# A change to a kernel

A Trainium2 kernel in Tile. Each change is traced through the code before it is run; then its result is given, and at the end why.

## The inputs

From the reference program:

~~~python
D_MODEL = 1024
BATCH = 1
SEQ = 1024
DEPTH = 1
HEAD_DIM = 64
NSA_HEADS = 8
NSA_KV_HEADS = 2
SWA_HEADS = 8
SWA_KV_HEADS = 2
CMP_BLOCK = 32
CMP_STRIDE = 16
CMP_HIDDEN = 256
SLC_BLOCK = 64
N_SELECT = 16
NSA_WINDOW = 512
SWA_WINDOW = 128
Q_BLOCK = 128
RMS_EPS = 1e-6
NEG = -1e30
BIG = 1e30
NSA_WIDTH = NSA_HEADS * HEAD_DIM
SWA_WIDTH = SWA_HEADS * HEAD_DIM
KV_NSA = NSA_KV_HEADS * HEAD_DIM
KV_SWA = SWA_KV_HEADS * HEAD_DIM
SPLIT_SIZES = (NSA_WIDTH, 2 * KV_NSA, 2 * KV_NSA, 2 * KV_NSA, 3 * NSA_HEADS, NSA_WIDTH,
               SWA_WIDTH, 2 * KV_SWA, SWA_WIDTH, 2 * D_MODEL)
D_IN = sum(SPLIT_SIZES)
kernel_name = 'hybrid_nsa_swa_sink_gated_block'
_drawn_inputs = setup_inputs
def setup_inputs(seed: int = 0) -> dict:
    key = jax.random.key(seed)
    ks = jax.random.split(key, 20)
    D, L, dh = D_MODEL, DEPTH, HEAD_DIM
    nrm = lambda k, shape, fan: jax.random.normal(k, shape, jnp.float32) * (fan ** -0.5)
    return {
        'x': jax.random.normal(ks[0], (BATCH, SEQ, D), jnp.float32),
        'c': jax.random.normal(ks[1], (BATCH, D), jnp.float32),
        'w_ada': nrm(ks[2], (L, D, 3 * D), D) * 0.5,
        'b_ada': 0.01 * jax.random.normal(ks[3], (L, 3 * D), jnp.float32),
        'g_pre': 1.0 + 0.05 * jax.random.normal(ks[4], (L, D), jnp.float32),
        'g_post': 1.0 + 0.05 * jax.random.normal(ks[5], (L, D), jnp.float32),
        'w_in': nrm(ks[6], (L, D, D_IN), D),
        'pe_cmp_k': 0.02 * jax.random.normal(ks[7], (L, CMP_BLOCK, dh), jnp.float32),
        'pe_cmp_v': 0.02 * jax.random.normal(ks[8], (L, CMP_BLOCK, dh), jnp.float32),
        'w_cmp_k1': nrm(ks[9], (L, CMP_BLOCK * dh, CMP_HIDDEN), CMP_BLOCK * dh),
        'w_cmp_k2': nrm(ks[10], (L, CMP_HIDDEN, dh), CMP_HIDDEN),
        'w_cmp_v1': nrm(ks[11], (L, CMP_BLOCK * dh, CMP_HIDDEN), CMP_BLOCK * dh),
        'w_cmp_v2': nrm(ks[12], (L, CMP_HIDDEN, dh), CMP_HIDDEN),
        'w_o_nsa': nrm(ks[13], (L, NSA_WIDTH, D), NSA_WIDTH),
        'w_o_swa': nrm(ks[14], (L, SWA_WIDTH, D), SWA_WIDTH),
        'w_out': nrm(ks[15], (L, D, D), D),
        'sinks': jax.random.normal(ks[16], (L, SWA_HEADS), jnp.float32),
    }
def setup_inputs(seed=0):
    import zlib
    import numpy as np
    out = dict(_drawn_inputs(seed))
    spreads = {}
    factors = {'b_ada': 4.259, 'pe_cmp_k': 64.0, 'pe_cmp_v': 8.0}
    for name, (base, spread) in spreads.items():
        noise = np.random.default_rng([zlib.crc32(name.encode()), seed]).standard_normal(out[name].shape)
        drawn = base * np.exp(spread * noise) if base else spread * noise
        out[name] = __import__('jax').numpy.asarray(drawn.astype(out[name].dtype))
    for name, factor in factors.items():
        out[name] = (out[name] * factor).astype(out[name].dtype)
    return out
~~~

## The kernel

This version passes the check below. Parts that the changes do not touch are left out, as marked.

~~~python
from contextlib import ExitStack
import concourse.bass as bass
import concourse.tile as tile
from concourse import mybir
from concourse.masks import make_identity
F32 = mybir.dt.float32
F32R = mybir.dt.float32r
AF = mybir.ActivationFunctionType
ALU = mybir.AluOpType
PSUM = bass.MemoryType.PSUM
DRAM = bass.MemoryType.DRAM
P = 128
D = 1024
S = 1024
HS = 512
KC = D // P
NT = S // P
EPS = 1e-6
LATE = (0.5, 0.5)
LAG = 4
WARM = (7, 6, 3, 1, 1)
WBUFS = 6
AHEAD = 3
PRIO = 1500
BIGF = 3.0e38
OFF_QA, OFF_KC, OFF_VC, OFF_KS, OFF_VS, OFF_KW, OFF_VW = 0, 512, 640, 768, 896, 1024, 1152
OFF_GN, OFF_ZA, OFF_QB, OFF_KB, OFF_VB, OFF_ZB, OFF_MG = 1280, 1304, 1816, 2328, 2456, 2584, 3096
def w_blocks():
    names, cols = [], []
    def add(name, pieces):
        names.append(name)
        cols.append(pieces)
    add("KB", [(OFF_KB, 128)])
    add("KCR", [(OFF_KC, 128)])
    add("VCR", [(OFF_VC, 128)])
    for g in range(2):
        for p in range(2):
            add(f"QB{g}{p}", [(OFF_QB + (2 * g + p) * 128, 128)])
    for g in range(2):
        for p in range(2):
            add(f"QA{g}{p}", [(OFF_QA + (2 * g + p) * 128, 128)])
        add(f"KA{g}", [(OFF_KS + 64 * g, 64), (OFF_KW + 64 * g, 64)])
    for k in range(4):
        add(f"ZA{k}", [(OFF_ZA + k * 128, 128)])
    for k in range(4):
        add(f"ZB{k}", [(OFF_ZB + k * 128, 128)])
    for m in range(8):
        add(f"MA{m}", [(OFF_MG + m * 128, 128)])
        add(f"MB{m}", [(OFF_MG + 1024 + m * 128, 128)])
    return names, cols
W_NAMES, W_COLS = w_blocks()
PAIRS = [("ZA0", "ZA1"), ("ZA2", "ZA3")] + [(f"MA{2 * m}", f"MA{2 * m + 1}") for m in range(4)] + [(f"MB{m + 4}", f"MB{m}") for m in range(4)]
NP = len(PAIRS)
# ... lines 54 to 59 stand in the diff
def hybrid_kernel(tc, io, out):
    nc = tc.nc
    es = ExitStack()
    main = es.enter_context(tc.tile_pool(name="main", bufs=1))
    wp = es.enter_context(tc.tile_pool(name="wp", bufs=2))
    sm = es.enter_context(tc.tile_pool(name="sm", bufs=1, side="right"))
    dram = es.enter_context(tc.tile_pool(name="dram", bufs=1, space=DRAM))
    ps = es.enter_context(tc.tile_pool(name="ps", bufs=1, space=PSUM))
    BANKS = {"s": 3, "pt": 2, "pv": 1, "pj": 2}
    def bank(tag):
        return ps.tile([P, 512], F32, tag=tag, name=f"b_{tag}", bufs=BANKS[tag])
    last = {}
    def chain(tag, ins):
        if tag in last and last[tag].ins.engine == ins.ins.engine:
            tc.add_manual_dep(
                ins.ins, last[tag].ins.name,
                mybir.DependencyInfo(mybir.DependencyClass.NoSync, mybir.DependencyReason.DATA), reason=tag)
        last[tag] = ins
    marks = []
    hold = [None]
    ended = []
    done = [0.0]
    owed = []
    def mark(ins, columns):
        for o in [o for o in owed if o[0] <= done[0]]:
            after(ins, o[1])
            owed.remove(o)
        marks.append((done[0], ins))
        done[0] += columns / 2400
    def held(at):
        return next((ins for d, ins in reversed(marks) if d <= at), marks[0][1])
    def after(ins, other):
        tc.add_manual_dep(
            ins.ins, other.ins.name,
            mybir.DependencyInfo(mybir.DependencyClass.NoSync, mybir.DependencyReason.DATA), reason="pace")
    cyc = [0]
    def anybank():
        order = ["s", "pt", "pj", "s", "pv", "pt", "s", "pj"]
        cyc[0] += 1
        return bank(order[cyc[0] % 8])
    main.tile([P, 96], F32, name="pad")
    ident = main.tile([P, P], F32, name="ident")
    make_identity(nc, ident)
    ones = main.tile([P, P], F32, name="ones")
    nc.vector.memset(ones, 1.0)
    neg1 = sm.tile([P, 1], F32, name="neg1")
    nc.vector.memset(neg1, -0.5)
    smalls = sm.tile([P, 64], F32, name="smalls")
    nc.scalar.dma_start(smalls, io["smalls"])
    g_pre, b_sh, b_sc, b_gt = (smalls[:, 8 * k : 8 * k + 8] for k in range(4))
    g_post = smalls[:, 32:40]
    nsink = sm.tile([P, 8], F32, name="nsink")
    nc.vector.tensor_scalar(nsink, smalls[:, 40:48], -1.0, None, ALU.mult)
    cvalid = smalls[:, 48:49]
    mod = sm.tile([P, 24], F32, name="mod")
    amod = sm.tile([P, 8], F32, name="amod")
    gates = sm.tile([P, NT, 3, 2, 4], F32, name="gates")
    hh = [[main.tile([P, HS], F32R, name=f"hh{k}", tag=f"hh{k}_{n}") for n in range(2)] for k in range(KC)]
    hl = [[main.tile([P, HS], F32R, name=f"hl{k}", tag=f"hl{k}_{n}") for n in range(2)] for k in range(KC)]
    o_dram = [dram.tile([P, S], F32, name=f"od{k}", tag=f"od{k}") for k in range(8)]
    KH = KC // 2
    s_dram = [{n: dram.tile([P, KH, P], F32, name=f"s{n}{p}", tag=f"s{n}{p}") for n in ("S1", "S2", "S3", "S4")}
              for p in range(NP)]
    x_dram, u_dram, e_dram = ([dram.tile([P, HS], F32, name=f"{n}d{p}", tag=f"{n}d{p}") for p in range(NP)]
# ... lines 124 to 129 left out
    def raw_half(src, shape=(P, KH, P)):
        raw = wp.tile(shape, F32, name="wraw", tag="wraw", bufs=3)
        chain("wraw", nc.sync.dma_start(raw, src))
        return raw, shape
    cast_count = [0]
    def split_half(raw, shape, low=None):
        wh = wp.tile(shape, F32R, name="wh", tag="wh", bufs=WBUFS)
        wl = wp.tile(shape, F32R, name="wl", tag="wl", bufs=WBUFS)
        if low is None and hold[0] is None and not ended:
            cast_count[0] += 1
            if cast_count[0] < 3:
                after(ins := nc.vector.tensor_copy(wh, raw), last["dve"])
                last["cast"] = ins
            else:
                after(ins := nc.scalar.copy(wh, raw), last["act"])
# ... lines 145 to 147 left out
        if low is None:
# ... lines 149 to 153 left out
    def load_half(src, shape=(P, KH, P), low=None):
        return split_half(*raw_half(src, shape), low=low)
    def load_block_raw(name):
        src = io["w_blk"][W_IDX[name]]
        return [raw_half(src[:, KH * j : KH * j + KH, :]) for j in range(2)]
    def load_block(name, low=None):
        return [split_half(*raw, low=low) for raw in load_block_raw(name)]
    def proj_half(w, half, get, between=None):
        t = get()
        for kc in range(KC):
            mid = between() if between and kc == 2 else None
            if mid:
                after(mid, ins)
            wh, wl = (x[:, kc % KH, :] for x in w[kc // KH])
            ins = nc.tensor.matmul(t, lhsT=wh, rhs=hh[kc][half], start=(kc == 0), stop=False)
            if mid:
                after(ins, mid)
            if kc == 0:
                chain("pj", ins)
                if hold[0] is not None:
                    after(ins, hold[0])
# ... lines 175 to 181 left out
    def v_products(half, k, i, t, w):
        sl = slice(i * P, i * P + P)
# ... lines 184 to 194 left out
    def in_turn(products, between=(), at=2):
        for n in range(3):
            if n == at:
# ... lines 198 to 217 left out
    def form_gates(half):
        ge = gates[:, 4 * half : 4 * half + 4].rearrange("p i b g r -> p (i b g r)")
        after(nc.scalar.activation(ge, ge, AF.Exp, scale=-1.0), last["act"])
# ... lines 221 to 231 left out
    with tc.tile_pool(name="pro", bufs=1, reuse_waits="tile") as pro:
        def load(tile, src):
            chain("ld", nc.sync.dma_start(tile, src))
# ... lines 235 to 254 left out
        def keep_warm(n):
            for _ in range(n):
# ... lines 257 to 259 left out
        def adapt_high(half, k, src, t):
            sc, sh = (amod if half == 0 else mod[:, 8:])[:, k : k + 1], mod[:, k : k + 1]
            act(nc.scalar.activation(hh[k][half], src, AF.Identity, bias=sh, scale=sc))
            act(nc.scalar.activation(t, src, AF.Identity, bias=sh, scale=sc))
# ... lines 264 to 275 left out
        was = [new_wa() for _ in range(4)]
        rows = [pro.tile([P, D], F32, name="xr", tag="xr", bufs=4) for _ in range(4)]
        raws = [pro.tile([P, 408 + 384], F32, name="wfr", tag="wfr", bufs=2) for _ in range(2)]
# ... lines 279 to 286 left out
        def load_ada(blk):
# ... lines 288 to 290 left out
            for n in range(parts):
                ns = slice(n * D // parts, (n + 1) * D // parts)
# ... lines 293 to 305 left out
        with tc.high_priority():
# ... lines 307 to 341 left out
            for n in range(2):
                ns = slice(n * HS, n * HS + HS)
# ... lines 344 to 375 left out
        src = io["w_blk"][W_IDX["VCR"]]
        raw_v, xn = [], []
        for j in range(2):
            raw_v.append(raw_half(src[:, KH * j : KH * j + KH, :]))
# ... lines 380 to 408 left out
        sp = bank("s")
        tk = proj_half(wk, 0, lambda: bank("pv"))
        tv = proj_half(wv, 0, lambda: bank("pt"), lambda: nc.tensor.matmul(sp, lhsT=ones, rhs=dg, start=True, stop=True))
        rstd = pro.tile([P, HS], F32, name="rstd", tag="rstd", bufs=1)
        act(nc.scalar.copy(rstd, sp))
# ... lines 414 to 425 left out
            adapt_low(1, k, xs1[k])
    kq = attn_es.enter_context(tc.tile_pool(name="kq", bufs=1, reuse_waits="tile"))
    vc2 = kq.tile([P, 2, 2, 2, 64], F32R, name="vc2")
    Q = {}
    K = {}
    def q_block(mixer, g, p, half, w, t=None, act=lambda i: i, dve=lambda i: i):
        if t is None:
            t = proj_half(w, half, lambda: bank("pj"))
        for r in range(2):
            h = 4 * g + 2 * p + r
            qs = -(2.0 ** (h + 1)) / 8.0
            q = kq.tile([P, HS], F32R, name="q", tag="q", bufs=8)
            src = t[64 * r : 64 * r + 64, :]
            hi, lo = q[64 * r : 64 * r + 64, :], q[64 - 64 * r : 128 - 64 * r, :]
            chain("q", act(nc.scalar.mul(hi, src, qs)))
            dve(nc.vector.scalar_tensor_tensor(lo, src, qs, hi.bitcast(F32), ALU.mult, ALU.subtract))
            Q[(mixer, h, half)] = q
    def k_block(keys, half, w, t=None, act=lambda i: i, dve=lambda i: i):
        if t is None:
            t = proj_half(w, half, lambda: bank("pj"))
        for r in range(2):
            src = t[64 * r : 64 * r + 64, :]
            pre, tag, bufs = (P, "kts", 8) if keys[r][0] == "slc" or half else (0, "kt", 6)
            khp = kq.tile([P, pre + HS], F32R, name="kh", tag=tag, bufs=bufs)
            klp = kq.tile([P, pre + HS], F32R, name="kl", tag=tag, bufs=bufs)
            kh, kl = khp[:, pre:], klp[:, pre:]
            hi, lo = kh[64 * r : 64 * r + 64, :], kl[64 * r : 64 * r + 64, :]
            chain(tag, act(nc.scalar.copy(hi, src)))
            if pre and keys[r][0] != "slc":
                before = K[(keys[r], 0)]
                for to, was in zip((khp, klp), before):
                    after(nc.sync.dma_start(to[:, :P].bitcast(F32), was[:, HS - P :].bitcast(F32)), last["pj"])
            elif pre:
                nc.scalar.copy(khp[:, pre - 64 : pre], kc2[:, 0, keys[r][1], :].bitcast(F32))
                nc.scalar.copy(klp[:, pre - 64 : pre], kc2[:, 1, keys[r][1], :].bitcast(F32))
            dve(nc.vector.tensor_tensor(lo, src, hi.bitcast(F32), ALU.subtract))
            o0, o1 = 64 - 64 * r, 128 - 64 * r
            nc.sync.dma_start(kh[o0:o1, :].bitcast(F32), hi.bitcast(F32))
            nc.sync.dma_start(kl[o0:o1, :].bitcast(F32), lo.bitcast(F32))
            K[(keys[r], half)] = (khp, klp)
    def q_fills(mixer, g, half):
        return [lambda p=p: q_block(mixer, g, p, half, load_block(f"Q{mixer}{g}{p}")) for p in range(2)]
    def k_fills(mixer, g, half):
        if mixer == "B":
            return [lambda: k_block([("swa", 0), ("swa", 1)], half, load_block("KB"))]
        return [lambda: k_block([("slc", g), ("win", g)], half, load_block(f"KA{g}"))]
    z_count = [0]
    def z_out(name, half, t):
        if half == 0:
            spilled[name] = dram.tile([P, S], F32, name=f"sp_{name}", tag=f"sp_{name}")
        z_count[0] += 1
        if hold[0] is None and z_count[0] % 3:
            sp = kq.tile([P, HS], F32, name="sp", tag="kt", bufs=6)
        else:
            sp = kq.tile([P, HS], F32, name="sp", tag="sp", bufs=1)
        nc.scalar.activation(sp, t, AF.Tanh, scale=0.5)
        nc.vector.scalar_tensor_tensor(sp, sp, 1.0, t, ALU.add, ALU.mult)
        nc.sync.dma_start(spilled[name][:, half * HS : half * HS + HS], sp)
    def store(dst, tile):
        nc.sync.dma_start(dst, tile)
    def half_of(name, half):
# ... lines 487 to 518 stand in the diff
    def raw_half_product(p, j, w, get, between=None):
        t = get()
        for kc in range(KH):
            hi, lo = hh[KH * j + kc][0], hl[KH * j + kc][0]
            ins = nc.tensor.matmul(t, lhsT=w[0][:, kc, :], rhs=hi, start=(kc == 0), stop=False)
            if kc == 0:
                chain("pj", ins)
                if hold[0] is not None:
                    after(ins, hold[0])
                if between:
                    between(ins)
            nc.tensor.matmul(t, lhsT=w[0][:, kc, :], rhs=lo, start=False, stop=False)
            ins = nc.tensor.matmul(t, lhsT=w[1][:, kc, :], rhs=hi, start=False, stop=(kc == KH - 1))
        return t, ins
    def z_steps(names, pairs):
        def in_turn_with(ins):
            for earlier in ("mlp", "z"):
                if earlier in last:
                    after(ins, last[earlier])
        blocks = names + [PAIRS[p][0] for p in pairs]
        w = load_block(blocks[0])
        for n, name in enumerate(names):
            for half in range(2):
                t = bank(("s", "pj")[z_count[0] % 2])
                for kc in range(KC):
                    wh, wl = (x[:, kc % KH, :] for x in w[kc // KH])
                    ins = nc.tensor.matmul(t, lhsT=wh, rhs=hh[kc][half], start=(kc == 0), stop=False)
                    if kc == 0:
                        chain("pj", ins)
                    if kc in (0, 4):
                        in_turn_with(ins)
                    nc.tensor.matmul(t, lhsT=wh, rhs=hl[kc][half], start=False, stop=False)
                    ins = nc.tensor.matmul(t, lhsT=wl, rhs=hh[kc][half], start=False, stop=(kc == KC - 1))
                    if kc == 3:
                        yield ins
                last["z"] = ins
                z_out(name, half, t)
                if half == 0 and n + 1 < len(blocks):
                    following = load_block(blocks[n + 1])
                yield ins
            w = following
        for n, p in enumerate(pairs):
            ends = raw_ends(p)
            if len(names) + n + 1 < len(blocks):
                following = load_block(blocks[len(names) + n + 1])
            for j in range(2):
                t, ins = raw_half_product(p, j, w[j], lambda: bank(("s", "pj")[j]), in_turn_with)
                last["z"] = ins
                ends[j](t)
                yield ins
            w = following
    spilled = {}
    vb = [bank("s") for _ in range(3)]
    for k in range(KC):
        in_turn([v_products(1, k, i, vb[i], vw_all[k]) for i in range(3)])
    k_block([("swa", 0), ("swa", 1)], 0, None, fb[0], act, dve)
    t = bank("pj")
    for k in range(KC):
        in_turn([v_products(1, k, 3, t, vw_all[k])])
    v_out(4, vb[0])
    v_out(5, vb[1])
    v_out(6, vb[2])
# ... lines 581 to 587 left out
    def z_step():
        n = len(z_done)
        z_done.append(next(zs))
        for f in z_work.pop(n, []):
            after(f(), z_done[n])
    def at_mark(n, f):
        z_work.setdefault(n, []).append(f)
    def input_sums(k):
        t = {}
        def fetch(name, kk):
            t[name] = kq.tile([P, HS], F32R, name="q", tag="q", bufs=8).bitcast(F32)
            return nc.sync.dma_start(t[name], h_dram[kk])
        def whole(name, kk):
            t[name] = kq.tile([P, HS], F32R, name="q", tag="q", bufs=8).bitcast(F32)
# ... lines 602 to 606 left out
        for n, f in ((0, lambda: fetch("12", k)), (0, lambda: fetch("22", k + 4)), (0, lambda: whole("11", k)),
                     (1, lambda: whole("21", k + 4)), (1, lambda: form("22", "22", "12", ALU.subtract)),
# ... lines 609 to 615 left out
    def gate_half(h):
        def get():
            gate_c["raw"] = kq.tile([P, HS], F32, name="cg", tag="kt", bufs=6)
# ... lines 619 to 624 left out
    with tc.tile_pool(name="c1", bufs=1, reuse_waits="tile") as c1:
        flats = []
        def gate_sums(n):
            h, j, row = n // 4, n % 4, []
            start = 1 + 5 * (n // 2) + 2 * (n % 2)
            def fetch():
                if n % 2:
                    row.append(c1.tile([P, 2, HS], F32, name="gr", tag="craw", bufs=2))
                else:
                    row.append(kq.tile([P, 2, HS], F32, name="gr", tag="DC"))
                src = io["w_adaT"][(16 + 2 * j) * P : (18 + 2 * j) * P, h * HS : h * HS + HS]
                return nc.scalar.dma_start(row[0], src.rearrange("(r p) t -> p r t", r=2))
# ... lines 637 to 651 left out
        raws = [c1.tile([P, 16, 64], F32, name="craw", tag="craw", bufs=2) for _ in range(2)]
# ... lines 653 to 658 left out
        def blocks_of(side):
            raw = raws[side]
            pe = sm.tile([P, 16], F32, name="pe", tag="pe", bufs=2)
            after(nc.scalar.dma_start(pe, io["peT"][side]), last["act"])
            flat = c1.tile([P, 16, P], F32, name="flat", tag="flat", bufs=1)
            nc.gpsimd.memset(flat[:, :, 126:], 0.0)
            for g in range(2):
                rg = raw[64 * g : 64 * g + 64]
                for j in range(2):
                    ins = nc.scalar.copy(flat[64 * j : 64 * j + 64, :, 63 * g : 63 * g + 63], rg[:, :, j : j + 63])
                    after(ins, last["act"])
            ins = nc.vector.tensor_tensor(
                flat[:, :, :126], flat[:, :, :126], pe.unsqueeze(2).broadcast_to([P, 16, 126]), ALU.add)
            after(ins, last["cast"])
            flats.append(flat)
        split_flats = {}
        def split_flat(side, j):
            part = flats[side][:, 8 * j : 8 * j + 8]
            fh, fl = (c1.tile([P, 8, P], F32R, name=f"{x}{j}", tag=f"{x}{j}", bufs=1) for x in ("fh", "fl"))
            after(nc.scalar.copy(fh, part), z_done[-1])
            after(nc.vector.tensor_tensor(fl, part, fh.bitcast(F32), ALU.subtract), last["cast"])
            split_flats[side, j] = fh, fl
        def mlp(side):
# ... lines 682 to 687 left out
            for n in range(8):
                raw = c1.tile([P, HS], F32, name="w1raw", tag="w1raw", bufs=3)
                chain("w1raw", nc.scalar.dma_start(raw, io["w1"][side, n]))
                w1h, w1l = (kq.tile([P, P + HS], F32R, name="w1", tag="kts", bufs=8)[:, :HS] for _ in range(2))
# ... lines 692 to 694 left out
                for l in (2 * n, 2 * n + 1):
                    h, lo = (x[:, l % 2 * 256 : l % 2 * 256 + 256] for x in (w1h, w1l))
                    ins = nc.tensor.matmul(t[:, :256], lhsT=fh[:, l % 8, :], rhs=h, start=(l == 0), stop=False)
                    if l == 2 * n:
                        after(ins, z_done[-1])
# ... lines 700 to 716 left out
        def mlp_end(side, he):
            t = bank("pt")
            for k in range(2):
                ins = nc.tensor.transpose(t[:, k * P : k * P + 126], he[:126, k * P : k * P + P], ident[:126, :126])
                after(ins, z_done[-1])
# ... lines 722 to 726 left out
            if side == 0:
                w2 = c1.tile([P, 2, P], F32, name="w2k", tag="w2")
                nc.scalar.dma_start(w2, io["w2k"])
                for k in range(2):
                    ins = nc.tensor.matmul(
                        t[:, :126], lhsT=w2[:, k, :], rhs=h1T[:, k, :], start=(k == 0), stop=(k == 1))
                    after(ins, z_done[-1])
# ... lines 734 to 738 left out
            else:
                w2 = c1.tile([P, 2, 64], F32, name="w2v", tag="w2")
                nc.scalar.dma_start(w2, io["w2v"])
                for g in range(2):
                    for k in range(2):
# ... lines 744 to 746 left out
                        after(ins, z_done[-1])
# ... lines 748 to 756 left out
        zs = z_steps([f"ZB{b}" for b in range(4)], RAW[0])
        for _ in range(4):
# ... lines 759 to 771 left out
    def pair_sums(p, get):
# ... lines 773 to 775 left out
        def load(when):
            quads.extend(get(when))
        def step(name, to, x, y, op_, when):
            after(nc.gpsimd.tensor_tensor(quads[to], quads[x], quads[y], op_), held(when))
            nc.sync.dma_start(s_dram[p][name].rearrange("p k t -> p (k t)"), quads[to])
        return [load] + [lambda when, f=f: step(*f, when) for f in steps]
    nc.vector.tensor_tensor(amod, mod[:, 16:24], g_post, ALU.mult)
    DC = kq.tile([P, S], F32, name="DC", tag="DC")
    after(nc.scalar.dma_start(DC, io["DC"]), last["cast"])
    at = attn_es.enter_context(tc.tile_pool(name="at", bufs=1, reuse_waits="tile"))
    tables = {}
    def load_tables(mixer):
        tab = at.tile([P, HS + P], F32, name="tab", tag="tab", bufs=1)
# ... lines 789 to 796 left out
        for half in range(2):
# ... lines 798 to 801 left out
    pieces = []
    def pump():
        while pieces and pieces[0][0] <= done[0]:
            at, f = pieces.pop(0)
            with tc.high_priority(offset=-PRIO):
                f(at)
    cmp_scores = {}
    pcs = []
    for n in range(4):
        pcs.append(at.tile([P, P], F32, name=f"pc{n}", tag=f"pc{n}"))
# ... lines 812 to 816 left out
    def scores(mixer, g, i, br):
        half, qo = i // 4, (i % 4) * P
# ... lines 819 to 824 left out
        else:
# ... lines 826 to 833 left out
            elif br == "slc" and i % 4 == 3:
                h0, b0, _ = parts.pop()
# ... lines 836 to 840 left out
            if br == "slc":
                minc = sm.tile([P, 4], F32, name="minc", tag="minc", bufs=2)
                pairs = [pc_pair() for _ in range(2)]
                rowc = [pairs[r // 2][:, 64 * (r % 2) : 64 * (r % 2) + 63] for r in range(4)]
                cmp_scores[(g, i)] = minc, rowc, pairs
        tag, width = {
            "slc": ("ps", S), "win": ("pw", 640), "cmp": ("pc", 0), "swa": ("ps", S + 4)}[br]
        for r in range(4):
            h = 4 * g + r
            pump()
            if len(rows) < 4:
                q = Q[(mixer, h, half)][:, qo : qo + P]
                if br != "swa" or r == 0:
                    row = whole_row = at.tile([P, width], F32, name=tag, tag=tag, bufs=4)
# ... lines 855 to 861 left out
                for c, (kh_half, b0, nb) in enumerate(parts):
                    sp = bank("s")
# ... lines 864 to 879 left out
                    ins = nc.tensor.matmul(sp[:, :n_in], lhsT=q, rhs=rh, start=True, stop=False)
                    chain("s", ins)
                    mark(ins, 2 * n_in)
                    nc.tensor.matmul(sp[:, :n_in], lhsT=q, rhs=rl, start=False, stop=True)
# ... lines 884 to 889 left out
                    ins = nc.vector.tensor_tensor_reduce(
                        out=row[:, off : off + w], in0=sp[:, pre : pre + w], in1=dist, scale=2.0 ** -(h + 1),
# ... lines 892 to 894 left out
                    if pre:
                        nc.vector.tensor_tensor_reduce(
                            out=rowc[r], in0=sp[:, :63], in1=tables["DCMP"][:, 56 - 8 * i : 119 - 8 * i],
# ... lines 898 to 914 left out
    def weigh_pairs(g, pairs, pv):
# ... lines 916 to 922 left out
        ph = at.tile([P, 512], F32R, name="ph", tag="ph", bufs=2)[:, :256]
        pl = at.tile([P, 512], F32R, name="pl", tag="pl", bufs=2)[:, :256]
        nc.scalar.copy(ph, t[:, :256])
        nc.vector.tensor_tensor(pl, t[:, :256], ph.bitcast(F32), ALU.subtract)
        heads = pv.rearrange("d (p r q) -> d r p q", p=2, r=2)
        for n, part in enumerate((ph, pl)):
            for r in range(2):
                nc.tensor.matmul(
                    heads[:, r], lhsT=vc2[:, r, g].rearrange("p a d -> p (a d)"), rhs=part,
                    start=False, stop=(n == 1 and r == 1))
    def weigh(mixer, g, i, br, tiles, pv, first, last):
# ... lines 934 to 939 left out
        for n, (off, v) in enumerate(todo):
# ... lines 941 to 948 left out
            ph = at.tile([P, 512], F32R, name="ph", tag="ph", bufs=2)
            pl = at.tile([P, 512], F32R, name="pl", tag="pl", bufs=2)
# ... lines 951 to 956 left out
    def finish(mixer, g, i, pv):
        if mixer == "B":
            end = g == 1 and i == NT - 1
            zt = at.tile([64, 512], F32, name="zb", tag="pw", bufs=4)
            ot = at.tile([64, 512], F32, name="ob", tag="zt" if end else "pw", bufs=1 if end else 4)
            zt = zt.rearrange("d (r t) -> d r t", r=4)
        else:
            zt = at.tile([64, 4, P], F32, name="zt", tag="zt", bufs=1)
            ot = at.tile([64, 512], F32, name="ot", tag="ot", bufs=1)
        ps_ = [p for p in range(2) if mixer == "B" or i >= GATED[g][p][0] and i < GATED[g][p][1]]
        for p in ps_:
            src = spilled[f"Z{mixer}{2 * g + p}"]
            chain("zt", nc.sync.dma_start(
                zt[:, 2 * p : 2 * p + 2, :], src.rearrange("(r d) t -> d r t", r=2)[:, :, i * P : i * P + P]))
        nc.scalar.copy(ot, pv[64:128, :])
        nc.vector.tensor_tensor(ot, pv[0:64, :], ot, ALU.add)
        if ps_:
            cs = slice(256 * ps_[0], 256 * ps_[-1] + 256)
            nc.gpsimd.tensor_tensor(ot[:, cs], ot[:, cs], zt.rearrange("d r t -> d (r t)")[:, cs], ALU.mult)
        for p in range(2):
            dst = o_dram[(4 if mixer == "B" else 0) + 2 * g + p]
# ... lines 978 to 980 left out
    class Weights:
        def __init__(self, src):
            self.src, self.w = src, None
        def load(self):
            if self.w is None:
                self.w = load_half(self.src)
            return self.w
    class Part:
        def __init__(self, weights, rhs, first=None, out=None, before=None):
            self.weights, self.rhs, self.first, self.out, self.before = weights, rhs, first, out, before
            self.stop = out is not None
            self.then = None
        def piece(self, k, at, ahead):
            if k == 0:
                for p in ahead:
                    p.weights.load()
                hold[0] = held(at - AHEAD)
                if self.before:
                    self.before()
                if self.first is None:
# ... lines 1001 to 1003 left out
            hold[0] = held(at - AHEAD)
            wh, wl = self.weights.load()
            rhs = self.rhs()
            for kc in (2 * k, 2 * k + 1):
                hi, lo = rhs[kc]
                ins = nc.tensor.matmul(
                    self.t, lhsT=wh[:, kc, :], rhs=hi, start=(self.first is None and kc == 0), stop=False)
                if kc == 2 * k:
                    chain("pj", ins)
                    after(ins, hold[0])
# ... lines 1014 to 1016 left out
            owed.append((at + LAG, ins))
# ... lines 1018 to 1028 left out
        for half in halves:
# ... lines 1030 to 1032 left out
    class Late:
        def __init__(self, p):
            self.p = p
        def whole(self):
# ... lines 1037 to 1045 left out
    def set_load(name, j, half):
        sets[name] = res = []
        for k in range(KH):
            kk = KH * j + k
            pair = [main.tile([P, HS], F32R, name=f"{x}t{kk}", tag=f"{x}{kk}_{half}") for x in ("hh", "hl")]
            nc.sync.dma_start(pair[1].bitcast(F32), t_dram[name][k])
            res.append(pair)
    def set_form(name, ks):
        for k in ks:
            hi, lo = sets[name][k]
            after(nc.scalar.copy(hi, lo.bitcast(F32)), hold[0])
            nc.gpsimd.tensor_tensor(lo, lo.bitcast(F32), hi.bitcast(F32), ALU.subtract)
    def paced_form(name, k, at):
        hold[0] = held(at)
        set_form(name, (k,))
    def ahead_of(part, f):
        was = part.before
        def both():
            f()
            if was:
                was()
        part.before = both
    def t_set(name):
        return lambda: sets[name]
    def behind(part, f):
        part.then = f
    def raw_products(ps_):
        res = []
        for p in ps_:
            a = PAIRS[p][0]
            keep, whole_ = raw_ends(p)
            res += [Part(Weights(quarter_of(a, 0)), h_set(0, 0), None, keep),
                    Part(Weights(quarter_of(a, 1)), h_set(1, 0), None, whole_)]
        return res
    def turned_products(p):
        a = PAIRS[p][0]
        c = {}
        def keep(t):
            c["y"] = kq.tile([P, HS], F32, name="acc", tag="kt", bufs=6)
            nc.scalar.copy(c["y"], t)
        def whole_(t):
            x = kq.tile([P, HS], F32, name="acc", tag="kt", bufs=6)
            nc.scalar.copy(x, t)
            store(x_dram[p], x)
            nc.gpsimd.tensor_tensor(c["y"], c["y"], x, ALU.add)
            store(half_of(a, 0), c["y"])
        return (Part(Weights(quarter_of(a, 0)), h_set(0, 0), None, whole_),
                Part(Weights(quarter_of(a, 1)), h_set(1, 0), None, keep))
    def fresh(src):
        t = kq.tile([P, HS], F32, name="acc", tag="kt", bufs=6)
        nc.sync.dma_start(t, src)
        return t
    def middle_products(p, apart=False):
        a = PAIRS[p][0]
        c = {}
        def get():
            c["u"] = fresh(x_dram[p])
        def out_u(t):
            nc.vector.tensor_tensor(c["u"], c["u"], t, ALU.add)
            store(u_dram[p], c["u"])
        def out_e(t):
            c["e"] = kq.tile([P, HS], F32, name="acc", tag="kt", bufs=6)
            nc.vector.tensor_tensor(c["e"], c["u"], t, ALU.add)
            store(e_dram[p], c["e"])
        def out_c(t):
            sp = kq.tile([P, HS], F32, name="sp", tag="sp", bufs=1)
            nc.vector.tensor_tensor(sp, c["e"], t, ALU.add)
            settle(a, 1, sp, c["e"])
        def again():
            c["u"] = fresh(u_dram[p])
        return [Part(Weights(s_dram[p]["S2"]), t_set("T2"), None, out_u, get),
                Part(Weights(s_dram[p]["S1"]), t_set("T1"), None, out_e, again if apart else None),
                Part(Weights(s_dram[p]["S4"]), h_set(1, 1), None, out_c)]
    def last_products(p):
# ... lines 1120 to 1136 stand in the diff
        def get(when):
            res = []
            for name in PAIRS[p]:
                t = at.tile([P, S], F32, name="ps", tag="ps", bufs=4)
                after(nc.sync.dma_start(t.rearrange("p (k t) -> p k t", k=KC), io["w_blk"][W_IDX[name]]), held(when))
                res += [t[:, :HS], t[:, HS:]]
            return res
        return pair_sums(p, get)
    def paced_sums(p):
        def get(when):
            a11, a12 = (kq.tile([P, HS], F32, name="sa", tag="kts", bufs=8) for _ in range(2))
            a21, a22 = (kq.tile([P, HS], F32, name="sb", tag="kt", bufs=6) for _ in range(2))
            for n, t in ((2, a21), (3, a22), (0, a11), (1, a12)):
                after(nc.sync.dma_start(t.rearrange("p (k t) -> p k t", k=KH), quarter_of(PAIRS[p][n // 2], n % 2)),
                      held(when))
            return a11, a12, a21, a22
        return pair_sums(p, get)
    late = [Late(p) for p in RAW[1]]
    n_late = len(late)
    late_done = [0]
    units = [("B", 0), ("B", 1), ("A", 0), ("A", 1)]
    whole = []
    for mixer, g in units:
        columns = 0
        for i in range(NT):
            for br in ["swa"] if mixer == "B" else ["slc", "win", "cmp"]:
                nb = {"swa": min(i, 1), "slc": i, "win": min(i, 4), "cmp": 0}[br] + 1
                columns += 1650 if br == "cmp" else 2048 * nb + 8 * (nb * P + 64 * (br == "slc"))
        whole.append(columns / 2400)
    for u, (mixer, g) in enumerate(units):
        if g == 0:
            load_tables(mixer)
        begun = done[0]
        brs = ["swa"] if mixer == "B" else ["slc", "win", "cmp"]
        tasks = [(i, br) for i in range(NT) for br in brs]
        nt = len(tasks)
        at_step = {}
        def spread(fs, lo, hi):
            for n, f in enumerate(fs):
                at_step.setdefault(int(lo + (hi - lo) * n / len(fs)), []).append(f)
        if mixer == "B":
            own = [] if u == 1 else k_fills(mixer, g, 1)
            spread(own + q_fills(mixer, g, 1), 0, 3 * nt // 8)
            m2, g2 = units[u + 1]
            nk = k_fills(m2, g2, 0) if m2 == "A" else []
            spread(nk + q_fills(m2, g2, 0), nt // 2, nt)
            for n, p in enumerate(SUMS[u]):
                for f, share in zip(late_sums(p), (0.12, 0.3, 0.35, 0.4, 0.45)):
                    pieces.append((begun + whole[u] * (share + 0.42 * n), f))
            pieces.sort(key=lambda x: x[0])
        else:
            if u == 2:
                line = raw_products(RAW[2][:1]) + plan_k(g, 1) + plan_q("A", g, 1)
                q0, q1 = (parts(f"QA1{p}", [0], lambda name, half, t, p=p: q_block("A", 1, p, half, None, t), (1, 0))
                          for p in range(2))
                k1 = parts("KA1", [0], lambda name, half, t: k_block([("slc", 1), ("win", 1)], half, None, t), (1, 0))
                z0, z1 = turned_products(RAW[2][1])
                line += q0 + [z1, q1[0], k1[0], q1[1], k1[1], z0]
                behind(k1[0], lambda: set_load("T2", 1, 0))
                behind(z0, lambda: set_load("T1", 0, 0))
                mids = [middle_products(p, True) for p in range(NMID)]
                at0 = len(line)
                line += [m[0] for m in mids] + sum((m[1:] for m in mids), [])
                for name, first in (("T2", at0 - 1.2), ("T1", at0 + 2)):
                    for k in range(KH):
                        pieces.append((begun + whole[u] * (first + 0.3 * k) / len(line),
                                       lambda at, name=name, k=k: paced_form(name, k, at)))
                for n, p in enumerate(SUMS[u]):
                    for f, share in zip(paced_sums(p), (0.0, 0.05, 0.07, 0.09, 0.11)):
                        pieces.append((begun + whole[u] * (share + 0.085 * n + 0.1), f))
            else:
                line = plan_k(g, 1) + plan_q("A", g, 1)
                behind(line[-1], lambda: set_load("T3", 0, 1))
                e = [last_products(p) for p in range(NP - 4)]
                for p in range(NMID, NP):
                    line += middle_products(p)
                    if p == NMID + 1:
                        line += [f[0] for f in e[:2]]
                behind(line[-1], lambda: set_load("T4", 1, 1))
                for n, p in enumerate(SUMS[u]):
                    for f, share in zip(paced_sums(p), (0.0, 0.05, 0.07, 0.09, 0.11)):
                        pieces.append((begun + whole[u] * (share + 0.12 * n + 0.16), f))
                at4 = len(line)
                line += [f[0] for f in e[2:]] + [f[1] for f in e]
                for name, first in (("T3", 8.5), ("T4", at4 + 2.6)):
# ... lines 1222 to 1236 stand in the diff
                    f.before = None
            for n, f in enumerate(line):
                ahead = line[n : n + 1 + LOOK]
                for k in range(2):
                    pieces.append((begun + whole[u] * (n + k / 2) / len(line),
                                   lambda at, f=f, k=k, ahead=ahead: f.piece(k, at, ahead)))
            pieces.sort(key=lambda x: x[0])
        prev = None
        pvs = {}
        def second(task):
            i, br, tiles = task
            if br == brs[0]:
                pvs[i] = bank("pv")
            weigh(mixer, g, i, br, tiles, pvs[i], br == brs[0], br == brs[-1])
            if br == brs[-1]:
                finish(mixer, g, i, pvs.pop(i))
        for n, (i, br) in enumerate(tasks):
            with tc.high_priority(offset=PRIO):
                if br == "cmp":
                    second(prev)
                    tiles = scores(mixer, g, i, br)
                else:
                    tiles = scores(mixer, g, i, br)
                    if prev:
                        second(prev)
            prev = (i, br, tiles)
            hold[0] = held(done[0] - AHEAD)
            for f in at_step.get(n, []):
                f()
            now = done[0] - begun
            while mixer == "B":
                part = ((late_done[0] + 0.5) / n_late - sum(LATE[:u])) / LATE[u]
                if part > 1 or part * whole[u] > now:
                    break
                hold[0] = held(begun + part * whole[u] - AHEAD)
                late.pop(0).whole()
                late_done[0] += 1
        with tc.high_priority(offset=PRIO):
            second(prev)
        for at, f in pieces:
            f(at)
        pieces.clear()
    hold[0] = None
    ended.append(True)
    attn_es.close()
    with tc.tile_pool(name="ot", bufs=1, reuse_waits="tile") as op:
        oh, ol = {}, {}
        def tmp(tag, bufs=2):
            return op.tile([P, HS], F32, name=tag, tag=tag, bufs=bufs)
        def heads_out(k):
            oh[k] = op.tile([P, S], F32R, name=f"oh{k}", tag=f"oh{k}")
            ol[k] = op.tile([P, S], F32R, name=f"ol{k}", tag=f"ol{k}")
            for half in range(2):
                sl = slice(half * HS, half * HS + HS)
                od = tmp("t1", 3)
                nc.sync.dma_start(od, o_dram[k][:, sl])
                nc.scalar.copy(oh[k][:, sl], od)
                nc.vector.tensor_tensor(ol[k][:, sl], od, oh[k][:, sl].bitcast(F32), ALU.subtract)
        for k in range(4, 8):
            heads_out(k)
        def merge_gate(name, half, dst):
            nc.sync.dma_start(dst, spilled[name][:, half * HS : half * HS + HS])
# ... lines 1299 to 1310 left out
        for n, p in enumerate(range(NP - 4, NP)):
            b = PAIRS[p][1]
            if n < 2:
                both_ = op.tile([P, S], F32, name="sgm", tag=f"ol{3 - n}")
# ... lines 1315 to 1317 left out
            nc.sync.dma_start(e, e_dram[p])
            nc.sync.dma_start(y, u_dram[p])
# ... lines 1320 to 1328 left out
        def gated(m, c, side, emit):
# ... lines 1330 to 1334 left out
            for half in range(2):
                sl = slice(half * HS, half * HS + HS)
# ... lines 1337 to 1348 left out
        ya = [op.tile([P, 4, S], F32, name=f"ym{j}", tag=f"ym{j}") for j in range(2)]
        W = {}
        def w_set(name, k, src, places):
            a, b = places
            W[name, k] = a, b
            return nc.scalar.copy(a, src), nc.gpsimd.tensor_tensor(b, src, a.bitcast(F32), ALU.subtract)
        def w_rows(k):
            rs = [op.tile([P, HS], F32, name="r", tag="r", bufs=7) for _ in range(2)]
# ... lines 1357 to 1359 left out
        def of_h(s, k):
            j, n = (4 * s + k) // 2, (4 * s + k) % 2
            return [main.tile([P, HS], F32R, name=f"{x}w{j}", tag=f"{x}{j}_{n}") for x in ("hh", "hl")]
# ... lines 1363 to 1365 left out
        lo_, hi_ = slice(0, HS), slice(HS, S)
# ... lines 1367 to 1398 left out
        def last_set():
            for k in range(4):
                raw = wp.tile([P, HS], F32, name="wraw", tag="wraw", bufs=3)
                nc.sync.dma_start(raw, io["w_out"][(k + 4) * P : (k + 5) * P, lo_])
                for ins, tag in zip(w_set("B21", k, raw, of_heads(f"oh{k}")), ("high", "pool")):
                    after(ins, last[tag])
# ... lines 1405 to 1413 left out
        def split_rows(src, eng):
            a = wp.tile([P, 4, P], F32R, name="wh", tag="wh", bufs=WBUFS)
            b = wp.tile([P, 4, P], F32R, name="wl", tag="wl", bufs=WBUFS)
            chain("high", nc.scalar.copy(a, src))
            chain("vector" if eng is nc.vector else "pool", eng.tensor_tensor(b, src, a.bitcast(F32), ALU.subtract))
            return a, b
        sums = {}
        def row_set(p, name):
            down, up = slice(p * P, p * P + P), slice(HS + p * P, HS + p * P + P)
# ... lines 1423 to 1437 left out
        def product(t, a, name, cols=slice(0, HS)):
            for k in range(4):
                bh, bl = (w[:, cols] for w in W[name, k])
# ... lines 1441 to 1444 left out
            for k in range(4):
                nc.tensor.matmul(t, lhsT=a[1][:, k, :], rhs=W[name, k][0][:, cols], start=False, stop=(k == 3))
        begun_rows = {}
        def rows_part(i, j, n, y):
            ns = slice(n * HS, n * HS + HS)
# ... lines 1450 to 1512 left out
        jk = [tmp("r", 7) for _ in range(2)]
        spare = [[ca[0][:, 0, :], ca[0][:, 1, :], ca[1][:, 0, :], ca[1][:, 1, :]],
                 [tmp("r", 7), tmp("r", 7), ca[2][:, 0, :], ca[2][:, 1, :]]]
        xrs = [tmp("r", 7) for _ in range(3)]
# ... lines 1517 to 1519 left out
        for step, (p, n, wn) in enumerate(todo):
            sets_to(step + 3)
            X, Y, V, Z = spare[p % 2]
            if step == len(todo) - 1:
                a = ready.pop((p, n))
                for m in range(2):
                    ms = slice(m * 256, m * 256 + 256)
# ... lines 1527 to 1572 left out
def kernel(**inputs):
# ... lines 1574 to 1579 left out
    cols = []
    for pieces in W_COLS:
        cols.append(np.concatenate([np.arange(a, a + n) for a, n in pieces]))
    w_blk = np.stack([w_in[:, c].reshape(KC, P, P).transpose(1, 0, 2) for c in cols])
    vcols = np.concatenate([np.arange(a, a + n) for a, n in
                            ((OFF_VS, 128), (OFF_VW, 128), (OFF_VB, 128), (OFF_GN, 24))])
    fcols = np.concatenate([vcols] + [cols[W_IDX[n]] for n in ("KB", "QB00", "QB01")])
# ... lines 1587 to 1599 left out
    j = np.arange(S)[None, :]
# ... lines 1601 to 1635 left out
    io = {k[3:]: nc.dram_tensor(k, v.shape, mybir.dt.from_np(v.dtype), kind="ExternalInput").ap()
          for k, v in arrays.items()}
    out = nc.dram_tensor("out_0", (S, D), F32, kind="ExternalOutput").ap()
# ... lines 1639 to 1641 left out
    return r.results[0]["out_0"].reshape(1, S, D)
~~~

## The check

Each version is built for the chip and then run in the instruction-level simulator with its race detector on. The run must end, and the outputs must be finite and agree with the reference within bounds. A version can fail by a data race, a semaphore race, a deadlock, NaN or inf, wrong values, a read of memory that it has not written, or a refusal by the build. The simulator fills memory that was never written with NaN and refuses most reads of bytes that still belong to an earlier tile. Tile gives a tile its slot at its first write; tiles of one tag take their slots in the order in which the code first writes them, while other ready work may be reordered; a deadlock over slots is found when the kernel is built.

## Change 1, to the kernel above

~~~diff
--- before.py
+++ after.py
@@ -54,6 +54,7 @@
 RAW = ((2, 3, 4, 5), (0, 1, 6, 7), (8, 9))
 SUMS = ((0, 1), (2, 3), (4, 5, 6, 7), (8, 9))
 NMID = 4
+AT_ONCE = (("ZA1", 0), ("ZA1", 1), ("ZA3", 0))
 GATED = (((0, 4), (8, 8)), ((0, 8), (6, 8)))
 LOOK = 3
 W_IDX = {n: i for i, n in enumerate(W_NAMES)}
@@ -487,32 +488,37 @@
         if name not in spilled:
             spilled[name] = dram.tile([P, S], F32, name=f"sp_{name}", tag=f"sp_{name}")
         return spilled[name][:, half * HS : half * HS + HS]
+    def of_queries(src):
+        t = kq.tile([P, HS], F32R, name="hd", tag="q", bufs=8).bitcast(F32)[:, : src.shape[-1]]
+        nc.sync.dma_start(t, src)
+        return t
+    def heads_of(name, half):
+        if (name, half) in AT_ONCE:
+            return of_queries(o_dram[int(name[2])][:, half * HS : half * HS + HS])
     def gate_heads(k, cols, z, o):
-        src = o_dram[k][:, cols]
-        nc.sync.dma_start(o, src)
         nc.gpsimd.tensor_tensor(o, o, z, ALU.mult)
-        nc.sync.dma_start(src, o)
-    def settle(name, half, tile, th=None):
+        nc.sync.dma_start(o_dram[k][:, cols], o)
+    def settle(name, half, tile, th=None, heads=None):
         if name.startswith("Z"):
             if th is None:
                 th = kq.tile([P, HS], F32, name="acc", tag="kt", bufs=6)
             nc.scalar.activation(th, tile, AF.Tanh, scale=0.5)
             nc.vector.scalar_tensor_tensor(tile, th, 1.0, tile, ALU.add, ALU.mult)
-            if (name, half) in (("ZA1", 0), ("ZA1", 1), ("ZA3", 0)):
-                gate_heads(int(name[2]), slice(half * HS, half * HS + HS), tile, th)
+            if heads is not None:
+                gate_heads(int(name[2]), slice(half * HS, half * HS + HS), tile, heads)
                 return
         store(half_of(name, half), tile)
     def raw_ends(p):
         c = {}
         def keep(t):
-            c["x"] = kq.tile([P, HS], F32, name="acc", tag="kt", bufs=6)
+            if hold[0] is None and p == RAW[0][0]:
+                c["x"] = kq.tile([P, HS], F32, name="sp", tag="sp", bufs=1)
+            else:
+                c["x"] = kq.tile([P, HS], F32, name="acc", tag="kt", bufs=6)
             nc.scalar.copy(c["x"], t)
             store(x_dram[p], c["x"])
         def whole_(t):
-            if hold[0] is None and p % 2:
-                sp = kq.tile([P, HS], F32, name="acc", tag="kt", bufs=6)
-            else:
-                sp = kq.tile([P, HS], F32, name="sp", tag="sp", bufs=1)
+            sp = c["x"] if hold[0] is None else kq.tile([P, HS], F32, name="sp", tag="sp", bufs=1)
             nc.vector.tensor_tensor(sp, c["x"], t, ALU.add)
             settle(PAIRS[p][0], 0, sp, c["x"])
         return keep, whole_
@@ -1120,17 +1126,17 @@
         b = PAIRS[p][1]
         c = {}
         def get():
-            c["e"], c["u"] = fresh(e_dram[p]), fresh(u_dram[p])
+            c["e"], c["u"], c["o"] = fresh(e_dram[p]), fresh(u_dram[p]), heads_of(b, 1)
         def out_7(t):
             nc.vector.tensor_tensor(c["u"], c["u"], t, ALU.add)
             store(u_dram[p], c["u"])
             nc.vector.tensor_tensor(c["e"], c["e"], t, ALU.add)
-            settle(b, 1, c["e"])
+            settle(b, 1, c["e"], None, c["o"])
         def again():
-            c["u"] = fresh(u_dram[p])
+            c["u"], c["o"] = fresh(u_dram[p]), heads_of(b, 0)
         def out_4(t):
             nc.vector.tensor_tensor(c["u"], c["u"], t, ALU.add)
-            settle(b, 0, c["u"])
+            settle(b, 0, c["u"], None, c["o"])
         return [Part(Weights(s_dram[p]["S3"]), t_set("T3"), None, out_7, get),
                 Part(Weights(quarter_of(b, 1)), t_set("T4"), None, out_4, again)]
     def late_sums(p):
@@ -1222,15 +1228,14 @@
                     for k in range(KH):
                         pieces.append((begun + whole[u] * (first + 0.35 * k) / len(line),
                                        lambda at, name=name, k=k: paced_form(name, k, at)))
-                def earlier_heads(k, cols):
-                    def f(at):
-                        n = cols.stop - cols.start
-                        z, o = (kq.tile([P, HS], F32, name="acc", tag="kt", bufs=6)[:, :n] for _ in range(2))
-                        after(nc.sync.dma_start(z, spilled[f"ZA{k}"][:, cols]), held(at))
-                        gate_heads(k, cols, z, o)
-                    return f
-                pieces.append((begun + whole[u] * 0.52, earlier_heads(0, slice(HS, S))))
-                pieces.append((begun + whole[u] * 0.67, earlier_heads(3, slice(HS, HS + 256))))
+                def earlier_heads(k, cols, when):
+                    got = []
+                    def read(at):
+                        got.extend(of_queries(src[:, cols]) for src in (spilled[f"ZA{k}"], o_dram[k]))
+                    pieces.append((begun + whole[u] * (when - 0.05), read))
+                    pieces.append((begun + whole[u] * when, lambda at: gate_heads(k, cols, *got)))
+                earlier_heads(0, slice(HS, S), 0.55)
+                earlier_heads(3, slice(HS, HS + 256), 0.75)
             for n, f in enumerate(line[1:]):
                 if f.before:
                     ahead_of(line[n], f.before)
~~~

### Trace

1. Diff hunks in order.
 - `AT_ONCE`: a module tuple naming the three gated half-blocks that `settle` used to test inline.
 - `of_queries`, `heads_of`: a new [128,512] tile of tag "q" (bufs=8), F32R seen as F32, filled by a sync DMA from DRAM.
 - `gate_heads`: no longer fetches `o`. `settle` takes a `heads` argument.
 - `raw_ends`: the sum in `whole_` is formed in place while `hold[0] is None`. Pair 2's `c["x"]` moves from tag "kt" to tag "sp" (bufs=1).
 - `last_products`: `get` and `again` also fetch `c["o"]`.
 - `earlier_heads`: split into a read at `when - 0.05` and a gate at `when` (0.55, 0.75). Its tiles move from "kt" to "q".

2. `raw_ends`, aliasing. With `hold[0] is None`, `sp = c["x"]`, so `settle(..., sp, c["x"])` has `tile` and `th` the same. Would the Tanh destroy its own input? Only for a name starting with "Z". `z_steps(..., RAW[0])` runs pairs 2, 3, 4, 5, and `PAIRS[2..5][0]` are MA0, MA2, MA4, MA6. They go straight to `store`. Pairs 0 and 1 (ZA0, ZA2) are in RAW[1], built as `Late`. Those run after `hold[0] = held(...)` in the task loop, so they get a separate "sp" tile with `th` in "kt". The alias never meets a Z name.

3. In-place add. `store(x_dram[p], c["x"])` reads the tile by DMA, then `tensor_tensor(sp, c["x"], t, ALU.add)` overwrites it. This write-after-read is on one tile and Tile tracks it, so x_dram holds the plain product. One PSUM input and one SBUF input on VectorE is legal.

4. Slot "sp", bufs=1. `z_out` uses it at z_count 3 and 6 of the eight ZB half-blocks, and the eighth goes to "kt". Pair 2's `keep` comes after the sixth, and its `whole_` makes no second "sp". Had `hold[0]` become set between the two, a second "sp" would be asked for while the first is live. The generator is driven by `z_step` before the units loop that first sets `hold[0]`; the lines that exhaust it are left out, but nothing printed in the units loop calls `z_step`.

5. "kt" during z_steps. `k_block` swa half 0 holds four of six. Pairs 3 and 5 formerly used `x` plus another "kt" and now use one, and pair 2 uses none. Demand falls.

6. Who writes the bytes fetched by `heads_of`? `last_products(0)` has b = ZA1 and p=1 has b = ZA3. `("ZA3", 1)` is not in AT_ONCE, so `heads_of` gives None and `settle` stores the half as before. ZA1 reads o_dram[1], which `finish` writes for A, g=0, p=1, all in unit 2. ZA3 half 0 reads o_dram[3][:, :512], written by unit 3's tasks i=0..3. Pairs 2 to 5 get None and are M names.

7. The `before` hooks are moved one part earlier by `ahead_of(line[n], f.before)`. Taking plan_k plus plan_q as 2 + 4 parts (the shape of `k1` and the Q parts in unit 2; their definitions are left out), the line is 6 + 18 + 12 = 36 parts. e0[0] is at 12, e1[0] at 13, e0[1] at 30, e1[1] at 31. Thus ZA1 half 1 is fetched at part 11, ZA1 half 0 at 29, ZA3 half 0 at 30, which is 0.83 of the unit.

8. Does `again` overwrite `c["o"]` before `out_7` uses it? For p=0 `out_7` ends part 12 and `again` runs at 29. For p=5 `out_7` ends part 29 and `again` runs at 34. Each p has its own `c`. No overlap.

9. Columns in unit 3: slc blocks total 36, win 30, so 66·3072 + 8·(512 + 1650) = 220048. Through i=3 this is 20·3072 + 4·2162 = 70088, or 0.32. So o_dram[3] half 0 is complete well before 0.83. Later `finish` calls write columns 512 and up only.

10. `earlier_heads(3, slice(512,768), 0.75)` reads at 0.70 and needs `finish` of i=5. That runs in `second(prev)` after the scores of (6, slc). Through i=5: 41·3072 + 6·2162 = 138924. Taking off the pending cmp weighing (1650) and adding slc scores 8·(7·128 + 64) = 7680 gives 144954, which is 0.659. `finish(5)` therefore follows at about 0.666, and the printed `pump` then first reaches 0.70 later, in `weigh` of (6, slc). The read is written after the write, so Tile orders it.
 Its other source, ZA3 half 1 in `spilled`, is stored at the end of part 13 (about 0.38).

11. `earlier_heads(0, ...)` reads at 0.50. o_dram[0] is from unit 2, and ZA0 half 1 is settled by `middle_products(0)` in unit 2. `got` is filled before the gate piece since pieces are sorted by time. `gate_heads(k, cols, *got)` gets z = spilled, o = heads, the right order.

12. "q" slots. In unit 3, four Q tiles of half 0 and four of half 1 fill all eight. Could the first `of_queries` (part 11, 0.306) wait on a Q still needed by later code? Half 0's printed last use is `Q[(mixer, h, half)]` in scores for i=3. Its win scores end near 43350 - 1650 + 4608 + 1650 + 4096 = 52054, or 0.237; cmp's marked work is only the 1650 weighing. The request at 0.306 is thus written after those reads, and waits only on earlier PE work.

13. Peak of added q tiles: one (ZA1 half 1) to about 0.36, two at 0.50 to 0.55, two at 0.70 to 0.75, then ZA1 half 0 from 0.81 and ZA3 half 0 from 0.83. At most two live against four free slots. Even with a small shift of part count, the unit has no later Q tile that these could block, since `plan_q` comes first in the line.

14. Legality. The F32 view of an F32R "q" tile filled by DMA is the form `input_sums` already has in `fetch`. GpSimd multiplies SBUF by SBUF; the Trainium skill bars it only from PSUM. VectorE's `th` and `tile` stay in "kt". No dtype cast occurs on the sync DMA. No tag or size is added, so space does not grow.

15. Removed pieces. `after(..., held(at))` on the z fetch was pacing (NoSync) only. In `settle`, `th` was reused as `o` after the VectorE read; a separate tile removes that hazard. The write-back after the fetch of the same o_dram range depends through the tile and the DRAM tile.

16. Forecast: the riskiest new access is the fetch of o_dram heads into "q" slots at part 11. It is closed by the scores of i=3 preceding it in code order and by a peak of two tiles against four freed slots. The alias in `whole_` is closed by RAW[0] holding only M names. No fault is found on the printed lines, so the version is expected to pass. Residual doubt lies in the left-out plan lengths and in scheduling over the shared sync queue.

Verdict before the run: it passes the check (chance of passing: 83 in 100).

### Result

The version passed the check. It also gave the right result on a Trainium2 chip.

## Why change 1 passed

A near version produced NaN or inf:

~~~text
NonfiniteError: od3_121 has 16384 nan elements, 50%
~~~

From that version to this one:

~~~diff
--- before.py
+++ after.py
@@ -1236,5 +1236,5 @@
                     pieces.append((begun + whole[u] * when, lambda at: gate_heads(k, cols, *got)))
                 earlier_heads(0, slice(HS, S), 0.55)
-                earlier_heads(3, slice(HS, HS + 256), 0.69)
+                earlier_heads(3, slice(HS, HS + 256), 0.75)
             for n, f in enumerate(line[1:]):
                 if f.before:
~~~

The easiest place to break is the moved read of `o_dram[3]` columns 512:768, which hold query blocks 4 and 5. `earlier_heads` reads at `when - 0.05`, so with 0.75 the read falls at 0.70 of unit 3 (220048 columns). `finish` for block 5 is written only after `scores` of (6, slc), by about 146604 columns, or 0.666. The read is therefore written after the block's write and is ordered behind it.

With 0.69 the read falls at 0.64, 140831 columns. Block 5 without its pending cmp weighing stands at 137274, and each head of (6, slc) adds 1920. The `pump()` at head 2 (141114) issues the read before `second(prev)` reaches `finish`. Block 4's `finish`, written after the scores of (5, slc), comes near 0.50 (109626).

The message fits: 16384 NaN are 128 by 128, half of the 128 by 256 slice. The likely NaN access is this fetch, since the message names only the `od3` tile. The deciding rule comes from the code's writing order, with the check's NaN fill: a read written before its producer gets no wait on it. On a chip (not run) stale bytes would be gated and stored at 0.69 over block 5's finished heads.

The trace in hindsight. The forecast was right. Step 10 decided it: it placed `finish` of block 5 at 0.666 and the read at 0.70, the margin whose loss the near version shows. No step's count or ordering is false here, but step 16 ranked the fetch at part 11 as the riskiest access, where the read of step 10 has the narrower margin (0.666 to 0.70, against 0.237 to 0.306). Recounted: 220048 total, 70088 through block 3, 138924 through block 5, 144954 after the scores of (6, slc), 52054 in step 12, 36 parts in step 7. Steps 2, 4 and 7 rested in part on left-out lines (the `Late` body, the lines that run the `z_steps` generator to its end, the plan lengths). Step 10's split of the cmp marks is also unprinted, though either split keeps `finish` by 0.67. The pass settles the doubts about plan lengths and scheduling for this version as run.

To carry over. When a DRAM read is split from its use and issued earlier at a paced fraction of a unit, recompute that fraction against the point in code order where the last producer of every column is written, including the one-task lag of `second(prev)`.
